# A change to a kernel

A Trainium2 kernel in Tile. Each change is traced through the code before it is run; then its result is given, and at the end why.

## The inputs

From the reference program:

~~~python
D_MODEL = 1024
BATCH = 1
SEQ = 256
DEPTH = 1
SB_WIDTH = D_MODEL // 2
SB_HEAD_DIM = 64
SB_HEADS = SB_WIDTH // SB_HEAD_DIM
SB_BLOCK = 128
HGRN_WIDTH = D_MODEL // 2
HGRN_HEAD_DIM = 128
HGRN_HEADS = HGRN_WIDTH // HGRN_HEAD_DIM
HGRN_CHUNK = 64
N_EXPERTS = 32
TOP_K = 4
D_FF = D_MODEL
SWIGLU_ALPHA = 1.702
SWIGLU_LIMIT = 7.0
EXPERT_BLOCK = 128
DEEPNORM_ALPHA = (2 * DEPTH) ** 0.25
DEEPNORM_BETA = (8 * DEPTH) ** -0.25
LN_EPS = 1e-5
RMS_EPS = 1e-6
IN_SPLITS = (SB_WIDTH, SB_WIDTH, SB_WIDTH, HGRN_WIDTH, HGRN_WIDTH, HGRN_WIDTH, HGRN_WIDTH, D_MODEL, D_MODEL)
IN_WIDTH = sum(IN_SPLITS)
GRID_W = 64
HEAD_DIM = 64
NA_HEADS = D_MODEL // 256
NA_WIDTH = NA_HEADS * HEAD_DIM
NA_KR_MAX = 8
NA_KC = 16
MLA_HEADS = D_MODEL // 128
MLA_NOPE = 64
MLA_ROPE = 32
MLA_V = 64
MLA_Q_RANK = 384
MLA_KV_RANK = 256
MLA_WIDTH = MLA_HEADS * MLA_V
ROPE_THETA = 10000.0
Q_BLOCK = 128
CONV_WIDTH = D_MODEL // 4
CONV_K = 3
D_MIX = NA_WIDTH + MLA_WIDTH + CONV_WIDTH
EPS = 1e-6
def setup_inputs(seed=0):
    out = dict(first_inputs(seed))
    for name, value in second_inputs(seed + 1).items():
        if name != "x":
            out[name + "_2"] = value
    return out
def setup_inputs(seed=0):
    import zlib
    import numpy as np
    out = dict(_drawn_inputs(seed))
    spreads = {}
    factors = {'hgrn_lb_logits': 8.0,
     'hgrn_norm_g': 6.514,
     'router_b': 6.779,
     'expert_b_up': 8.0,
     'expert_b_down': 8.0,
     'norm1_g_2': 3.602,
     'norm2_g_2': 3.8,
     'na_q_g_2': 8.0,
     'na_k_g_2': 8.0,
     'na_rpb_2': 8.0,
     'mla_q_a_g_2': 8.0,
     'mla_kv_a_g_2': 4.115,
     'mla_qn_g_2': 8.0,
     'mla_kn_g_2': 8.0,
     'mla_qr_g_2': 8.0,
     'mla_kr_g_2': 8.0,
     'conv_b_2': 64.0,
     'out_norm_g_2': 3.978}
    for name, (base, spread) in spreads.items():
        noise = np.random.default_rng([zlib.crc32(name.encode()), seed]).standard_normal(out[name].shape)
        drawn = base * np.exp(spread * noise) if base else spread * noise
        out[name] = __import__('jax').numpy.asarray(drawn.astype(out[name].dtype))
    for name, factor in factors.items():
        out[name] = (out[name] * factor).astype(out[name].dtype)
    return out
~~~

## The kernel

This version passes the check below. Parts that the changes do not touch are left out, as marked.

~~~python
import math
from contextlib import ExitStack, contextmanager
import numpy as np
import concourse.bass as bass
import concourse.tile as tile
from concourse import mybir
from concourse._compat import with_exitstack
F32 = mybir.dt.float32
F32R = mybir.dt.float32r
I32 = mybir.dt.int32
AF = mybir.ActivationFunctionType
OP = mybir.AluOpType
PSUM = bass.MemoryType.PSUM
P = 128
T = 256
D = 1024
# ... lines 17 to 21 left out
NE = 32
CAP = 64
def _const_blocks():
# ... lines 25 to 27 left out
    b["ident"] = (s == t)
# ... lines 29 to 32 left out
    for l in range(NL):
        same = (s >> l) == (t >> l)
        levels.append(same & np.where((t >> l) & 1, s <= t, s > t))
        smask.append(((t >> l) == (s >> l) + 1) & (((s >> l) & 1) == 0))
# ... lines 37 to 49 left out
    for k, v in b.items():
        v = np.asarray(v, np.float32)
        out.append(v)
        at[k] = (off, v.shape[1])
        off += v.shape[1]
    return np.ascontiguousarray(np.concatenate(out, 1)), at
# ... lines 56 to 62 stand in the diff
    _o += _w
NCOL = _o
def pack_cols(I):
    def c(a):
        return np.ascontiguousarray(np.asarray(a).reshape(-1, P).T)
    def rows(*parts):
        v = np.concatenate([np.asarray(p).reshape(-1) for p in parts])
        return np.concatenate([v, np.zeros(P - v.size, v.dtype)]).reshape(P, 1)
    nq, nk = np.asarray(I["na_q_g_2"])[0], np.asarray(I["na_k_g_2"])[0]
# ... lines 72 to 78 stand in the diff
def spread_rpb(rpb):
    i = np.arange(64)
    dc = np.clip(i[None, :] - i[:, None] + 15, 0, 30)
    return np.ascontiguousarray(np.asarray(rpb)[0][:, 4:11][:, :, dc].transpose(2, 0, 1, 3))
class Env:
    pass
# ... lines 85 to 94 stand in the diff
    split_into(nc, hi, lo, src, hi_eng, lo_eng)
    return hi, lo
def split_into(nc, hi, lo, src, hi_eng="act", lo_eng="dve"):
    if hi_eng == "act":
        nc.scalar.activation(hi, src, AF.Copy)
    elif hi_eng == "dve":
        nc.vector.tensor_copy(hi, src)
    else:
        nc.gpsimd.tensor_copy(hi, src)
    e = nc.vector if lo_eng == "dve" else nc.gpsimd
    e.tensor_tensor(lo, src, hi, op=OP.subtract)
# ... lines 106 to 110 left out
def after(tc, *insts):
    with ExitStack() as ctx:
        for i in insts:
            ctx.enter_context(tc.issue_after(i.ins))
        yield
def setup(ctx, tc, A):
    nc = tc.nc
    E = Env()
    E.nc, E.tc = nc, tc
    E.w2, E.turn = None, 0
    E.w = ctx.enter_context(tc.tile_pool(name="w", bufs=NW))
    E.c = ctx.enter_context(tc.tile_pool(name="c", bufs=1))
    nc.scalar.preload_act_table_set("natural_log_exp_and_others")
    E.ident = E.c.tile([P, P], F32, name="ident")
    nc.sync.dma_start(E.ident, A["consts"][:, 0:P])
    E.cols = E.c.tile([P, NCOL], F32, name="cols")
    nc.sync.dma_start(E.cols, A["cols"])
    return E
def colv(E, name, i=0, n=1, r=slice(None)):
    o = COL[name][0] + i
    return E.cols[r, o:o + n]
def unit(E, src):
# ... lines 133 to 139 left out
    u = pool.tile(list(src.shape), F32, name=name)
    nc.sync.dma_start(u, src)
    return u
class Weights:
    def __init__(self, E, pool, srcs):
        self.E, self.pool, self.srcs, self.at, self.done, self.units = E, pool, srcs, 0, [], []
# ... lines 146 to 158 stand in the diff
        assert str(src) == str(self.srcs[i])
        self.at += 1
        self.ahead(i + 2)
        return self.done[i]
def row_bcast(E, pool, src, n, name, **kw):
    t = pool.tile([P, n], F32, name=name, **kw)
    E.nc.sync.dma_start(t, bass.AP(tensor=src.tensor, offset=src.offset, ap=[[0, P], [1, n]]))
    return t
class LayerNorm:
    def __init__(self, E, tm):
        self.E, self.tm = E, tm
        self.st = tm.tile([P, 2, 4, 6], F32, name="lnst", bufs=1)
    def chunk(self, h, i):
        for a in range(2):
            self.E.nc.vector.bn_stats(self.st[:, a, i], h[:, a, i * 256:(i + 1) * 256])
    def scales(self):
        nc, tm = self.E.nc, self.tm
        mv = tm.tile([P, 2, 2], F32, name="lnmv", bufs=1)
        rs = tm.tile([P, 2, 2], F32, name="lnrs", bufs=1)
        for a in range(2):
            nc.vector.bn_aggr(mv[:, a], self.st[:, a].rearrange("p a b -> p (a b)"))
        rsqrt(nc, rs[:, 0], mv[:, :, 1], 1e-5, rs[:, 1])
        self.mu, self.rs, self.nrs = mv[:, :, 0], rs[:, 0], rs[:, 1]
        nc.vector.tensor_scalar(self.nrs, self.rs, -1.0, None, op0=OP.mult)
    def normal(self, h, a, c):
        self.E.nc.vector.tensor_scalar(h[:, a, c], h[:, a, c], self.mu[:, a:a + 1], self.rs[:, a:a + 1],
                                       op0=OP.subtract, op1=OP.mult)
def phase_a(E, A, open_h1, experts):
    nc, tc = E.nc, E.tc
    with ExitStack() as ctx:
        al = ctx.enter_context(tc.tile_pool(name="al", bufs=1))
        sp2 = ctx.enter_context(tc.tile_pool(name="asp", bufs=4))
        tm = ctx.enter_context(tc.tile_pool(name="atm", bufs=2))
        pp = ctx.enter_context(tc.tile_pool(name="aps", bufs=2, space=PSUM))
# ... lines 193 to 202 left out
        wsplit = Weights(E, sp2, order)
        xsrc = A["x"][0].rearrange("(a p) d -> p a d", p=P)
        w0src = order[0].rearrange("(k p) c -> p k c", p=P)
        x = E.w.tile([P, 2, D], F32, name="u")
# ... lines 207 to 213 left out
        def turn_x(c):
            ps = pp.tile([P, 2, T], F32, name="one")
            for j in range(2):
                for a in range(2):
                    nc.tensor.transpose(ps[:, j, a * P:(a + 1) * P], x[:, a, (c + j) * P:(c + j + 1) * P], E.ident)
            split_into(nc, xTh[:, c:c + 2], xTl[:, c:c + 2], ps)
# ... lines 220 to 223 left out
        pf0 = pp.tile([P, 2, T], F32, name="pj")
        w0s = None
        for i in range(4):
            turn_x(2 * i)
            if i == 0:
                w0s = wsplit.split(w0, 8, 2)
                wsplit.units.append(w0)
                wsplit.done.append(w0s)
                wsplit.at = 1
# ... lines 233 to 235 left out
        wsplit.ahead(2)
        for k in (6, 7):
            mm_n(pf0, w0s, k)
        def proj_t(col):
            w = wsplit(win[:, col:col + 256])
            ps = pp.tile([P, 2, T], F32, name="pj")
# ... lines 242 to 245 left out
        def proj_n(col):
            w = wsplit(win[:, col:col + 256])
            ps = pp.tile([P, 2, T], F32, name="pj")
# ... lines 249 to 251 left out
        def sigm(e, ps):
            nc.scalar.activation(e, ps, AF.Exp, scale=-1.0)
# ... lines 254 to 267 left out
        ps = pp.tile([P, 4, P], F32, name="one")
# ... lines 269 to 475 left out
        def mod_step(n=1):
            for _ in range(n):
                M.step_sum(al2, pp, "one")
# ... lines 479 to 486 left out
            pss = [pp.tile([P, 2, T], F32, name="pj") for _ in range(2)]
# ... lines 488 to 499 left out
        for i in range(2):
# ... lines 501 to 506 left out
            if i == 0:
                x = unit(E, xsrc)
                ln = LayerNorm(E, tm)
# ... lines 510 to 515 left out
        X = experts()
# ... lines 517 to 538 left out
            ps = pp.tile([P, 2, T], F32, name="pj")
# ... lines 540 to 554 left out
        ps = pp.tile([P, 2, NE], F32, name="pj")
# ... lines 556 to 562 left out
def transpose_rows(E, pp, src, dst, tag, copy):
    nc = E.nc
    for c in range(0, 8, 2):
        ps = pp.tile([P, 2, T], F32, name=tag)
        for j in range(2):
            for a in range(2):
                nc.tensor.transpose(ps[:, j, a * P:(a + 1) * P], src[:, a, (c + j) * P:(c + j + 1) * P], E.ident)
        copy(dst, c, ps)
# ... lines 571 to 573 left out
        self.E, self.A, self.wup, self.wdn = E, A, A["expert_w_up"][0], A["expert_w_down"][0]
# ... lines 575 to 599 left out
        nc, E = self.E.nc, self.E
        nc.vector.tensor_tensor(self.grw, self.rw, colv(E, "l1g", 0, 8)[:, :, None].to_broadcast([P, 8, NE]),
                                op=OP.mult)
        ps = pp.tile([P, 2, NE], F32, name=tag)
# ... lines 604 to 606 left out
            nc.tensor.matmul(ps[:, 1], colv(E, "l1b", k).to_broadcast([P, P]), self.rw[:, k], start=False,
                             stop=(k == 7))
# ... lines 609 to 647 left out
    ps = pp.tile([P, 3, NE], F32, name="t")
# ... lines 649 to 671 left out
def phase_b(E, A, X, acc):
    nc, tc = E.nc, E.tc
    up_u, dn_u, bup, it = X.up_u, X.dn_u, X.bup, X.it
    with ExitStack() as ctx:
        b1 = ctx.enter_context(tc.tile_pool(name="b1", bufs=1))
        pp = ctx.enter_context(tc.tile_pool(name="bps", bufs=1, space=PSUM))
# ... lines 678 to 684 left out
        rp = octx.enter_context(tc.tile_pool(name="brt", bufs=1))
# ... lines 686 to 690 left out
        def scale_acc():
            lng = row_bcast(E, rp, A["ln1_g"], D, "lng")
            lnb = row_bcast(E, rp, A["ln1_b"], D, "lnb")
            for t in (lng, lnb):
                nc.scalar.activation(t, t, AF.Copy, scale=ALPHA)
            for a in range(2):
                e = nc.vector if a == 0 else nc.gpsimd
                e.tensor_tensor(acc[:, a], acc[:, a], lng, op=OP.mult)
                e.tensor_tensor(acc[:, a], acc[:, a], lnb, op=OP.add)
        def late():
            with after(tc, *sw_last, last_dg[0]):
# ... lines 702 to 704 left out
        def b_down():
            gT = b1.tile([NE, T], F32, name="gT")
            ps = pp.tile([P, 2, P], F32, name="t")
            for a in range(2):
                nc.tensor.transpose(ps[:NE, a], gates[:, a], E.ident)
            nc.scalar.activation(gT, ps[:NE], AF.Copy)
# ... lines 711 to 718 left out
        def prep_x(g):
# ... lines 720 to 730 left out
            for c in range(0, 8, 2):
# ... lines 732 to 740 left out
                for j in range(2):
                    g_, b_ = colv(E, "l1g", c + j), colv(E, "l1b", c + j)
                    if j == 0:
                        nc.scalar.activation(xg[:, c + j], ps[:, j], AF.Identity, bias=b_, scale=g_)
# ... lines 745 to 748 left out
        def prep_g(g):
            dg = Dm[g]
            for e in range(2):
                ps = pp.tile([P, 2, T], F32, name="t")
                for ee in range(2):
                    for a in range(2):
                        nc.tensor.transpose(ps[:, ee, a * P:(a + 1) * P],
                                            dg[:, a, 2 * e + ee].rearrange("p i s -> p (i s)"), E.ident)
                G = tm.tile([P, 2, T], F32, name="G", bufs=4)
                nc.scalar.activation(G, ps, AF.Copy)
                Gs[4 * g + 2 * e], Gs[4 * g + 2 * e + 1] = G[:, 0], G[:, 1]
        acts = {}
        def up(e):
# ... lines 762 to 764 left out
            sel_e = E.ident[0:NE, e:e + 1].to_broadcast([NE, CAP])
# ... lines 766 to 776 left out
        def dn(e):
            act = acts.pop(e)
            ps = pp.tile([P, 4, P], F32, name="t")
            for b in range(2):
                for j in range(2):
                    nc.tensor.transpose(ps[:, 2 * b + j], act[:, b, j * P:(j + 1) * P], E.ident)
            aT = tm.tile([P, 4, P], F32, name="aT")
            nc.scalar.activation(aT, ps, AF.Copy)
            y = pp.tile([P, 512], F32, name="y")
            for c in range(8):
                b, i, j = c // 4, (c // 2) % 2, c % 2
                for oh in range(2):
                    nc.tensor.matmul(y[oh * 64:(oh + 1) * 64], aT[:, 2 * b + j, i * 64:(i + 1) * 64],
                                     dn_u[e][c // 2][:, c % 2, oh * 512:(oh + 1) * 512], start=(c == 0), stop=(c == 7))
            ys = tm.tile([P, 512], F32, name="ys")
            nc.scalar.activation(ys, y, AF.Copy)
# ... lines 793 to 799 stand in the diff
        prep_x(0)
        ps = up(0)
        scale_acc()
        overflow(E, A, X, rp, pp, R, acc)
        octx.close()
        loaded = load_late(E, A, b1)
        tm = ctx.enter_context(tc.tile_pool(name="btm", bufs=2))
# ... lines 807 to 809 left out
        for e in range(1, NE + 1):
            if e == 2:
                late()
            if e < NE:
# ... lines 814 to 821 left out
def swiglu(nc, tm, ps, shape, n=""):
    g = tm.tile(shape, F32, name="swg" + n, bufs=1)
    s = tm.tile(shape, F32, name="sws" + n, bufs=1)
    l = tm.tile(shape, F32, name="swl" + n, bufs=1)
    act = tm.tile(shape, F32, name="act" + n)
    sl = (slice(None),) * (len(shape) - 1)
    nc.vector.tensor_scalar(g, ps[sl + (slice(0, None, 2),)], 7.0, None, op0=OP.min)
    sg = nc.scalar.activation(s, g, AF.Sigmoid, scale=1.702)
# ... lines 830 to 833 left out
def overflow(E, A, X, b1, pp, R, acc):
    nc, tc = E.nc, E.tc
    wup, wdn, bup = A["expert_w_up"][0], A["expert_w_down"][0], A["expert_b_up"][0]
    it = b1.tile([P, NE], F32, name="ite")
    nc.gpsimd.iota(it, pattern=[[1, NE]], base=0, channel_multiplier=0, allow_small_or_imprecise_dtypes=True)
# ... lines 839 to 842 left out
    with ExitStack() as ctx:
        tm = ctx.enter_context(tc.tile_pool(name="otm", bufs=1))
        with tc.If(nc.values_load(R.flag[0:1, 0:1], min_val=0, max_val=1) > 0):
            idr = tm.tile([P, P], F32R, name="idr")
            nc.scalar.activation(idr, E.ident, AF.Copy)
            hT = tm.tile([P, 8, T], F32, name="hT")
            for k in range(8):
# ... lines 850 to 854 left out
                nc.scalar.activation(hT[:, k], ps[:, 0], AF.Identity, bias=colv(E, "l1b", k), scale=colv(E, "l1g", k))
            with tc.For_i(0, NE, 1) as e:
                nc.vector.tensor_scalar(at, at, 1.0, None, op0=OP.add)
                for a in range(2):
                    w8 = tm.tile([P, NE], F32, name="w8")
# ... lines 860 to 864 left out
                    for b in range(2):
# ... lines 866 to 869 left out
                        for k in range(8):
                            u = tm.tile([P, D], F32, name="ou")
                            nc.sync.dma_start(u, wup[bass.ds(e, 1), k * P:(k + 1) * P, b * D:(b + 1) * D]
# ... lines 873 to 878 left out
                        for j in range(4):
                            nc.tensor.transpose(ps[:, j], act[:, j // 2, (j % 2) * P:(j % 2 + 1) * P], E.ident)
                        nc.scalar.activation(aT[:, 4 * b:4 * b + 4], ps, AF.Copy)
                    ys = [pp.tile([P, 512], F32, name=n) for n in ("y", "c")]
                    for c in range(8):
                        u = tm.tile([P, D], F32, name="ou")
# ... lines 885 to 890 left out
def load_late(E, A, tmp):
    nc = E.nc
    o, w = CAT["grp"]
    E.grp = E.late.tile([P, w], F32, name="kgrp")
# ... lines 895 to 905 left out
    E.bias = E.late.tile([P, 2, 4, T], F32, name="nabias")
# ... lines 907 to 912 left out
def prep_c(E, tmp, loaded):
# ... lines 914 to 921 left out
    E.cs = E.late.tile([P, 2, 2, 16], F32, name="cossin")
    magic = 1.5 * 2.0 ** 23
    c1 = 6.28125
    c2 = np.float32(2 * math.pi - c1)
    c2 = float((c2.view(np.uint32) & np.uint32(0xFFFFF000)).view(np.float32))
# ... lines 927 to 938 left out
    E.ropeC = E.late.tile([P, 2, 2, 32], F32, name="ropeC")
    E.ropeS = E.late.tile([P, 2, 2, 32], F32, name="ropeS")
# ... lines 941 to 946 left out
def prep_sin(E):
    nc = E.nc
    last = nc.scalar.activation(E.cs, E.cs, AF.Sin)
# ... lines 950 to 955 left out
def prep_mod(E, A):
    nc = E.nc
    E.mod = E.c.tile([P, 48], F32, name="mod")
    E.cact = E.c.tile([P, 8], F32, name="cact")
    e = E.c.tile([P, 8], F32, name="cacte")
    cv = colv(E, "c", 0, 8)
    nc.scalar.activation(e, cv, AF.Exp, scale=-1.0)
    nc.vector.tensor_scalar(e, e, 2.0 ** 62, None, op0=OP.min)
    nc.scalar.activation(e, e, AF.Ln, bias=1.0)
    nc.scalar.activation(e, e, AF.Exp, scale=-1.0)
    nc.vector.tensor_mul(E.cact, cv, e)
    E.one = E.c.tile([P, 1], F32, name="one1")
    nc.vector.memset(E.one, 1.0)
def prep_bias(E, loaded):
    ok = loaded[3]
    for a in range(2):
        b = E.bias[:, a].rearrange("p h (j w) -> p (h j) w", j=4)
        for i, op in ((0, OP.mult), (1, OP.add)):
            E.nc.gpsimd.tensor_tensor(b, b, ok[:, None, i * 64:(i + 1) * 64].to_broadcast([P, 16, 64]), op=op)
class Modulation:
    def __init__(self, E, A, thirds, rows):
        self.E, self.w, self.rows = E, A["w_ada_2"][0], rows
        self.todo = [(j, k) for j in thirds for k in range(8)]
    def load(self):
        if not self.todo:
            return None
        self.j, self.k = j, k = self.todo.pop(0)
        return unit(self.E, self.w[k * P:(k + 1) * P, j * 2048:(j + 1) * 2048])
    def step_sum(self, pool, pp, tag):
        nc, E = self.E.nc, self.E
        u = self.load()
# ... lines 987 to 989 left out
        if k == 0:
            self.acc = pool.tile([P, 2048], F32, name="moda")
            nc.scalar.activation(self.acc, u, AF.Copy, scale=E.cact[:, 0:1])
        else:
            nc.scalar.activation(u, u, AF.Copy, scale=E.cact[:, k:k + 1])
# ... lines 995 to 1001 left out
    def step_mm(self, pm, pp, tag):
        nc, E = self.E.nc, self.E
        u = self.load()
# ... lines 1005 to 1007 left out
        if k == 0:
            self.ps = pm.tile([P, 512], F32, name="modp")
# ... lines 1010 to 1014 left out
    def turn(self, src, pp, tag):
        nc, E, j = self.E.nc, self.E, self.j
        row = self.rows("modr")
        nc.gpsimd.memset(row, 0.0)
        for i in range(4):
            nc.scalar.activation(row[32 * i:32 * i + 1], src[32 * i:32 * i + 1], AF.Copy)
        ps = pp.tile([P, 4, P], F32, name=tag)
        for b in range(4):
            nc.tensor.transpose(ps[:, b], row[:, b * P:(b + 1) * P], E.ident)
        v = lambda t: t.rearrange("p (i b) -> p i b", b=4)
        nc.vector.tensor_tensor(v(E.mod[:, j * 16:(j + 1) * 16]), ps[:, :, 0:128:32].rearrange("p b i -> p i b"),
                                v(colv(E, "bada", j * 16, 16)), op=OP.add)
def phase_c(E, A, x1, out, tap):
    nc, tc = E.nc, E.tc
    with ExitStack() as ctx:
        c1 = ctx.enter_context(tc.tile_pool(name="c1", bufs=1))
        sp2 = ctx.enter_context(tc.tile_pool(name="csp", bufs=4))
        x1T = c1.tile([P, 8, T], F32, name="x1T")
        hTh = c1.tile([P, 8, T], F32R, name="hTh")
        hTl = c1.tile([P, 8, T], F32R, name="hTl")
# ... lines 1035 to 1044 left out
        wsplit = Weights(E, sp2, order)
        ab = c1.tile([P, 2, 8], F32, name="ab")
        def scale_ab(i):
            nc.vector.scalar_tensor_tensor(ab[:, i], E.mod[:, 8 + 24 * i:16 + 24 * i], 1.0,
                                           colv(E, "n1g" if i == 0 else "n2g", 0, 8), op0=OP.add, op1=OP.mult)
        scale_ab(0)
        mod = E.mod
        with ExitStack() as ctx2:
            c2 = ctx2.enter_context(tc.tile_pool(name="c2", bufs=1))
            tm = ctx2.enter_context(tc.tile_pool(name="ctm", bufs=2))
            pp = ctx2.enter_context(tc.tile_pool(name="cps", bufs=1, space=PSUM))
            pj_ctx = ctx2.enter_context(ExitStack())
            pj = pj_ctx.enter_context(tc.tile_pool(name="cpj", bufs=3, space=PSUM))
            pm_ = pj_ctx.enter_context(tc.tile_pool(name="cpm", bufs=1, space=PSUM))
            M = Modulation(E, A, (1, 2), lambda n: tm.tile([P, 512], F32, name=n, tag="gsq", bufs=3))
# ... lines 1060 to 1094 stand in the diff
                for k in range(8):
                    for a in range(2):
                        ts = slice(a * P, (a + 1) * P)
                        mm3(nc, ps[:, a], (hTh[:, k, ts], hTl[:, k, ts]), w(k, slice(0, 256)), k + a == 0, k + a == 8)
                return ps
            def proj_t(col):
                w = wsplit(win[:, col:col + 256])
                ps = pj.tile([P, 2, T], F32, name="pj")
                for k in range(8):
                    for j in range(2):
                        mm3(nc, ps[:, j], w(k, slice(j * P, (j + 1) * P)), (hTh[:, k], hTl[:, k]),
                            k + j == 0, k + j == 8)
                return ps
            def head_t(src, dst, width, heads, g, n):
                for h in range(0, heads, 2):
                    ps = pj.tile([P, 2, T], F32, name="pj")
                    for j in range(2):
                        for a in range(2):
                            nc.tensor.transpose(ps[:width, j, a * P:(a + 1) * P],
                                                src[:, a, (h + j) * width:(h + j + 1) * width], E.ident)
                    nc.scalar.activation(dst[:n, h:h + 2], ps[:n], AF.Copy, scale=g)
            def bc(r, n):
                return r[:, :, :, None].to_broadcast([P, 2, r.shape[2], n])
            gq = c2.tile([P, 1], F32, name="gq")
            nc.vector.tensor_scalar(gq, colv(E, "naq"), 0.125, None, op0=OP.mult)
            qn = c2.tile([P, 2, T], F32, name="qn")
            kn = c2.tile([P, 2, T], F32, name="kn")
            vna = c2.tile([P, 2, T], F32, name="vna")
            raw = c2.tile([P, 2, 768], F32, name="raw")
            ch = c2.tile([P, 5, T], F32R, name="ch", tag="mh")
            cl = c2.tile([P, 5, T], F32R, name="cl", tag="ml")
            vm = c2.tile([P, 2, 512], F32, name="vm", tag="lng")
            kc = c2.tile([P, 2, 8, 96], F32, name="kc")
            qc = c2.tile([P, 2, 8, 96], F32, name="qc")
            k3 = c2.tile([96, 8, T], F32, name="k3")
            q3 = c2.tile([96, 8, T], F32, name="q3")
            X = mybir.AxisListType.X
            def qk_norm(col):
                ps = proj_n(col)
                sq = tm.tile([P, 2, T], F32, name="gsq", bufs=3)
                nc.scalar.activation(sq, ps, AF.Square)
                st = tm.tile([P, 3, 2, 4], F32, name="st4")
                nc.vector.tensor_reduce(st[:, 0], sq.rearrange("p a (h d) -> p a h d", d=64), op=OP.add, axis=X)
                rsqrt(nc, st[:, 1], st[:, 0], 1e-6, st[:, 2], 1.0 / 64)
                nc.vector.tensor_tensor(sq.rearrange("p a (h d) -> p a h d", d=64),
                                        ps.rearrange("p a (h d) -> p a h d", d=64), bc(st[:, 1], 64), op=OP.mult)
                return sq
            def c_raw(i):
                nc.scalar.activation(raw[:, :, i * 256:(i + 1) * 256], proj_n(768 + i * 256), AF.Copy)
            def rope(dst, x, heads, i):
# ... lines 1145 to 1150 left out
                nc.vector.tensor_tensor(dst, x, y, op=OP.add)
            def c_norm():
                ss = tm.tile([P, 3, 2, 3], F32, name="css", bufs=1)
                parts = ((0, 384), (384, 640), (640, 672))
                for i, (c0, c1_) in enumerate(parts):
                    for a in range(2):
                        sq = tm.tile([P, 2, T], F32, name="gsq", bufs=3)
                        n = c1_ - c0
                        nc.scalar.activation(sq.rearrange("p a b -> p (a b)")[:, :n], raw[:, a, c0:c1_], AF.Square,
                                             scale=n ** -0.5, accum_out=ss[:, 0, a, i:i + 1])
                rsqrt(nc, ss[:, 1], ss[:, 0], 1e-6, ss[:, 2])
                for i, (c0, c1_) in enumerate(parts):
# ... lines 1163 to 1168 left out
            def c_t(js):
                for j in js:
                    ps = pj.tile([P, 2, T], F32, name="pj")
                    for a in range(2):
                        nc.tensor.transpose(ps[:, 0, a * P:(a + 1) * P], raw[:, a, j * P:(j + 1) * P], E.ident)
                    g = colv(E, "qag", j) if j < 3 else colv(E, "kvag", j - 3)
                    nc.scalar.activation(ch[:, j], ps[:, 0], AF.Copy, scale=g)
                    nc.vector.scalar_tensor_tensor(cl[:, j], ps[:, 0], g, ch[:, j], op0=OP.mult, op1=OP.subtract)
            def ukv(w, a):
                ts = slice(a * P, (a + 1) * P)
                for i in range(2):
                    ps = pj.tile([P, 4, P], F32, name="pj")
# ... lines 1181 to 1183 left out
                    nc.scalar.activation(vm[:, a, i * 256:(i + 1) * 256].rearrange("p (h d) -> p h d", d=64),
                                         ps[:, :, 64:], AF.Copy)
                    sq = tm.tile([P, 4, 64], F32, name="gsq", bufs=3)
                    nc.scalar.activation(sq, ps[:, :, :64], AF.Square)
                    st = tm.tile([P, 3, 4], F32, name="st5")
                    nc.vector.tensor_reduce(st[:, 0], sq, op=OP.add, axis=X)
# ... lines 1190 to 1193 left out
            def uq(hh):
                w = wsplit(wuq[:, hh * 384:(hh + 1) * 384])
                h4 = slice(4 * hh, 4 * hh + 4)
                for a in range(2):
                    ts = slice(a * P, (a + 1) * P)
                    pq = pj.tile([P, 512], F32, name="pj")
# ... lines 1200 to 1204 left out
                    st = tm.tile([P, 3, 2, 4], F32, name="st4")
# ... lines 1206 to 1216 left out
            def mix_norm(c, src):
# ... lines 1218 to 1220 left out
                def rest():
                    pm = pp.tile([P, 512], F32, name="t")
                    nc.tensor.matmul(pm[:, :T], E.grp, sq, start=True, stop=True)
                    rs = tm.tile([P, T], F32, name="mrs", bufs=1)
                    rsqrt(nc, rs, pm[:, :T], 1e-6, sq)
                    nc.vector.scalar_tensor_tensor(m, src, colv(E, "ong", c), rs, op0=OP.mult, op1=OP.mult)
                    split_into(nc, mh[:, c], ml[:, c], m)
                return rest
            cx = c2.tile([P, 2, T], F32, name="cx", tag="raw")
            cb = c2.tile([P, 2, T], F32, name="cb")
            cu = c2.tile([P, 2, T + 2], F32, name="cu", tag="lnb")
            def conv_a():
                nc.scalar.activation(cx, proj_t(1440), AF.Copy)
            def conv_b():
                nc.scalar.activation(cb, proj_t(1696), AF.Copy)
            def conv_c():
# ... lines 1237 to 1239 left out
                for j in range(2):
                    m = mix[:, 6 + j]
                    cw = lambda i: colv(E, "convw", 2 * i + j)
                    nc.vector.tensor_scalar(m, cu[:, j, 0:T], cw(0), colv(E, "convb", j), op0=OP.mult, op1=OP.add)
                    nc.vector.scalar_tensor_tensor(m, cu[:, j, 1:T + 1], cw(1), m, op0=OP.mult, op1=OP.add)
                    nc.vector.scalar_tensor_tensor(m, cu[:, j, 2:T + 2], cw(2), m, op0=OP.mult, op1=OP.add)
                    nc.vector.tensor_mul(m, m, cb[:, j])
                    rests.append(mix_norm(6 + j, m))
# ... lines 1248 to 1253 left out
            mod_step(2)
            c_t((3, 4, 0))
            nk = qk_norm(256)
            mod_step(2)
            c_t((1, 2))
            head_t(nq, qn, P, 2, gq, P)
            wkv = wsplit(wkv_)
            ukv(wkv, 0)
            mod_step()
            head_t(nk, kn, P, 2, colv(E, "nak"), P)
            ukv(wkv, 1)
            mod_step()
            uq(0)
            nc.scalar.activation(vna, proj_n(512), AF.Copy)
            mod_step()
            uq(1)
            mod_step()
            head_t(kc.rearrange("p a h d -> p a (h d)"), k3, 96, 8, colv(E, "kcat", r=slice(0, 96)), 96)
            rope(qc[:, :, :, 64:96], qr, 8, 0)
            PR, PV = {}, {}
            def score(i):
                ps = pp.tile([P, 2, T], F32, name="s", bufs=2)
                if i < 4:
                    hp, r = i // 2, slice((i % 2) * 64, (i % 2) * 64 + 64)
                    for a in range(2):
                        nc.tensor.matmul(ps[:, a], qn[r, hp, a * P:(a + 1) * P], kn[r, hp], start=(a == 0), stop=(a == 1))
                    s = tm.tile([P, 2, T], F32, name="sb", tag="gsq", bufs=3)
                    nc.vector.tensor_tensor(s, ps, E.bias[:, :, i], op=OP.add)
                    scale = 1.0
                else:
                    h = i - 4
                    for a in range(2):
                        nc.tensor.matmul(ps[:, a], q3[:, h, a * P:(a + 1) * P], k3[:, h], start=(a == 0), stop=(a == 1))
                    s, scale = ps, 96.0 ** -0.5
                pr = tm.tile([P, 2, T], F32, name="pr")
                st = tm.tile([P, 2, 2], F32, name="ast")
                nc.vector.tensor_reduce(st[:, 0], s, op=OP.max, axis=X, negate=True)
                if scale != 1.0:
                    nc.vector.tensor_scalar(st[:, 0], st[:, 0], scale, None, op0=OP.mult)
                for a in range(2):
                    nc.scalar.activation(pr[:, a], s[:, a], AF.Exp, bias=st[:, 0, a:a + 1], scale=scale,
                                         accum_out=st[:, 1, a:a + 1])
                nc.vector.reciprocal(st[:, 1], st[:, 1])
                for a in range(2):
                    nc.vector.tensor_scalar(pr[:, a], pr[:, a], st[:, 1, a:a + 1], None, op0=OP.mult)
                PR[i] = pr
            def turn(i):
                pt = pp.tile([P, 2, T], F32, name="t")
                for b in range(2):
                    for a in range(2):
                        nc.tensor.transpose(pt[:, b, a * P:(a + 1) * P], PR[i][:, a, b * P:(b + 1) * P], E.ident)
                pT = tm.tile([P, 2, T], F32, name="pT")
                nc.scalar.activation(pT, pt, AF.Copy)
                PV[i] = pT
            def weigh(i):
                if i % 2 == 0:
                    PV["o"] = pp.tile([P, 512], F32, name="o")
                po = PV["o"][(i % 2) * 64:(i % 2) * 64 + 64, :T]
                v, h = (vna, i) if i < 4 else (vm, i - 4)
                for b in range(2):
                    nc.tensor.matmul(po, v[:, b, h * 64:h * 64 + 64], PV[i][:, b], start=(b == 0), stop=(b == 1))
                if i % 2:
# ... lines 1316 to 1322 stand in the diff
                for k in range(2):
                    for c in range(8):
                        mm3(nc, wacc[c // 2][:, c % 2], w(k, slice(c * P, (c + 1) * P)), (mh[:, c0 + k], ml[:, c0 + k]),
                            first and k + c % 2 == 0, False)
            def open_wacc():
                pj_ctx.close()
                wp = ctx2.enter_context(tc.tile_pool(name="cwo", bufs=1, space=PSUM))
                wacc.extend(wp.tile([P, 2, T], F32, name=f"wo{i}") for i in range(4))
            later = []
            fill = {
# ... lines 1333 to 1339 stand in the diff
            }
            score(0)
            score(1)
            for i in range(12):
                if i in fill:
                    fill[i]()
                if i < 4:
                    mod_step()
# ... lines 1348 to 1351 left out
                later = weigh(i)
                for f in due:
                    f()
            for f in later:
                f()
# ... lines 1357 to 1363 stand in the diff
            for c in range(8):
                ps = wacc[c // 2][:, c % 2]
                for k in range(2):
                    mm3(nc, ps, w(k, slice(c * P, (c + 1) * P)), (mh[:, 4 + k], ml[:, 4 + k]), False, k + c % 2 == 2)
                if c % 2:
                    for cc in (c - 1, c):
                        nc.vector.scalar_tensor_tensor(x1T[:, cc], wacc[cc // 2][:, cc % 2], mod[:, 16 + cc:17 + cc],
                                                       x1T[:, cc], op0=OP.mult, op1=OP.add)
                        nc.scalar.activation(sqs[:, cc], x1T[:, cc], AF.Square)
            for c in range(8):
                nc.tensor.matmul(pm[:, :T], m1024, sqs[:, c], start=(c == 0), stop=(c == 7))
            r2 = c2.tile([P, T], F32, name="r2", tag="cb")
            rsqrt(nc, r2, pm[:, :T], 1e-6, sqs[:, 0])
# ... lines 1377 to 1384 stand in the diff
            c3 = ctx2.enter_context(tc.tile_pool(name="c3", bufs=1))
            tm = ctx2.enter_context(tc.tile_pool(name="dtm", bufs=2))
            ah = c3.tile([P, 22, T], F32R, name="ah")
            al = c3.tile([P, 22, T], F32R, name="al")
            with tc.tile_pool(name="dps", bufs=2, space=PSUM) as pp:
                for i in range(11):
                    pss = []
                    for base in (0, FF):
                        w = wsplit(wgu[:, base + i * 256:base + (i + 1) * 256])
                        ps = pp.tile([P, 2, T], F32, name="gu%d" % (base > 0))
                        for k in range(8):
                            for j in range(2):
                                mm3(nc, ps[:, j], w(k, slice(j * P, (j + 1) * P)), (hTh[:, k], hTl[:, k]),
                                    k + j == 0, k + j == 8)
                        pss.append(ps)
# ... lines 1400 to 1402 left out
                    split_into(nc, ah[:, 2 * i:2 * i + 2], al[:, 2 * i:2 * i + 2], s)
            with tc.tile_pool(name="eps", bufs=1, space=PSUM) as pp:
                pd = [pp.tile([P, 2, T], F32, name=f"pd{i}") for i in range(4)]
                for i in range(11):
                    w = wsplit(wd[i * 256:(i + 1) * 256, :])
                    for k in range(2):
                        kk = 2 * i + k
                        for c in range(8):
                            mm3(nc, pd[c // 2][:, c % 2], w(k, slice(c * P, (c + 1) * P)), (ah[:, kk], al[:, kk]),
                                kk + c % 2 == 0, kk + c % 2 == 22)
                o = c3.tile([P, 2, D], F32, name="o")
                for c in range(8):
                    nc.vector.scalar_tensor_tensor(x1T[:, c], pd[c // 2][:, c % 2], mod[:, 40 + c:41 + c], x1T[:, c],
                                                   op0=OP.mult, op1=OP.add)
                for a in range(2):
                    for c in range(0, 8, 4):
                        ps = pp.tile([P, 4, P], F32, name="t", bufs=2)
                        for j in range(4):
                            nc.tensor.transpose(ps[:, j], x1T[:, c + j, a * P:(a + 1) * P], E.ident)
                        nc.scalar.activation(o[:, a, c * P:(c + 4) * P], ps.rearrange("p a b -> p (a b)"), AF.Copy)
                    nc.sync.dma_start(out[0, a * P:(a + 1) * P, :], o[:, a])
_SMALL = ("hgrn_norm_g", "c_2", "norm1_g_2", "norm2_g_2", "na_q_g_2", "na_k_g_2", "mla_q_a_g_2", "mla_kv_a_g_2",
          "mla_qn_g_2", "mla_qr_g_2", "mla_kn_g_2", "mla_kr_g_2", "conv_w_2", "conv_b_2", "out_norm_g_2", "b_ada_2",
          "na_rpb_2", "ln1_g", "ln1_b")
_INS = ["x", "w_in", "hgrn_lb_logits", "w_branch_sb", "w_branch_hgrn", "w_out", "ln1_g", "ln1_b", "router_w",
        "router_b", "expert_w_up", "expert_b_up", "expert_w_down", "expert_b_down", "ln2_g", "ln2_b", "positions_2",
        "w_ada_2", "w_in_2", "mla_w_uq_2", "mla_w_ukv_2", "w_out_2", "w_gu_2", "w_down_2"]
@with_exitstack
def kernel_body(ctx, tc, A, out):
    nc = tc.nc
    E = setup(ctx, tc, A)
    prep_mod(E, A)
    wctx = ExitStack()
    X = []
    def open_h1():
        acc = ctx.enter_context(tc.tile_pool(name="h1p", bufs=1, side="right")).tile([P, 2, D], F32, name="acc")
        X.append(wctx.enter_context(tc.tile_pool(name="bc", bufs=1, side="right")))
        E.w2 = wctx.enter_context(tc.tile_pool(name="w2", bufs=NW2, side="right"))
        return acc
    acc, X = phase_a(E, A, open_h1, lambda: Experts(E, A, X[0]))
    E.late = ctx.enter_context(tc.tile_pool(name="late", bufs=1))
    phase_b(E, A, X, acc)
    wctx.close()
    E.w2 = None
# ... lines 1447 to 1449 left out
def kernel(**inputs):
# ... lines 1451 to 1458 left out
    arrays, A = {}, {}
    for name, a in given.items():
        arrays[f"in_{name}_dram"] = a
        A[name] = nc.dram_tensor(f"in_{name}_dram", a.shape, mybir.dt.from_np(a.dtype), kind="ExternalInput").ap()
    out = nc.dram_tensor("out_0_dram", (1, T, D), F32, kind="ExternalOutput").ap()
# ... lines 1464 to 1467 left out
~~~

## The check

Each version is built for the chip and then run in the instruction-level simulator with its race detector on. The run must end, and the outputs must be finite and agree with the reference within bounds. A version can fail by a data race, a semaphore race, a deadlock, NaN or inf, wrong values, a read of memory that it has not written, or a refusal by the build. The simulator fills memory that was never written with NaN and refuses most reads of bytes that still belong to an earlier tile. Tile gives a tile its slot at its first write; tiles of one tag take their slots in the order in which the code first writes them, while other ready work may be reordered; a deadlock over slots is found when the kernel is built. The race detector takes semaphore waits and drains, with what follows from them, as order. Queue order serves between TensorE's matmuls and transposes, except in the row-tile case below; on another engine it does not order a compute instruction's write after an earlier compute instruction's read, whatever the distance. It also counts as data races, when nothing orders them, two engines on one PSUM bank and 32-partition quadrant, reads included; two matmuls from different row tiles of one tiling mode into one bank and quadrant; and two Pool instructions in which different Q7 cores both read or both write the same 16 partitions, the cores being counted from each operand's start partition. A wait on an engine's compute instruction covers its earlier compute instructions. Most reads of SBUF or PSUM bytes last written under another tensor's name are refused, padding included.

## Change 1, to the kernel above

~~~diff
--- before.py
+++ after.py
@@ -56,7 +56,7 @@
 CONSTS, CAT = _const_blocks()
 NSMALL = CAT["smask"][0]
 _COLS = [("hng", 4), ("c", 8), ("n1g", 8), ("n2g", 8), ("naq", 1), ("nak", 1), ("qag", 3), ("kvag", 2), ("qcat", 1),
-         ("kcat", 1), ("convw", 6), ("convb", 2), ("ong", 8), ("bada", 48), ("l1g", 8), ("l1b", 8)]
+         ("kcat", 1), ("convw", 6), ("convb", 2), ("ong", 8), ("bada", 48), ("l1g", 8), ("l1b", 8), ("l2g", 8), ("l2b", 8)]
 COL, _o = {}, 0
 for _n, _w in _COLS:
     COL[_n] = (_o, _w)
@@ -72,7 +72,8 @@
     cols = [c(I["hgrn_norm_g"]), c(I["c_2"]), c(I["norm1_g_2"]), c(I["norm2_g_2"]), rows(nq, nq), rows(nk, nk),
             c(I["mla_q_a_g_2"]), c(I["mla_kv_a_g_2"]), rows(I["mla_qn_g_2"], np.ones(32, np.float32)),
             rows(I["mla_kn_g_2"], np.ones(32, np.float32)), c(I["conv_w_2"]), c(I["conv_b_2"]), c(I["out_norm_g_2"]),
-            c(I["b_ada_2"]), c(I["ln1_g"]), c(I["ln1_b"])]
+            c(I["b_ada_2"]), c(I["ln1_g"]), c(I["ln1_b"]),
+            c(I["ln2_g"]), c(I["ln2_b"])]
     return np.ascontiguousarray(np.concatenate(cols, 1))
 def pack_rope(I):
     return np.ascontiguousarray(np.concatenate([np.asarray(I["mla_qr_g_2"]), np.asarray(I["mla_kr_g_2"])], 0))
@@ -85,10 +86,10 @@
 def rsqrt(nc, dst, ms, eps, t, scale=1.0):
     nc.vector.tensor_scalar(t, ms, scale, eps, op0=OP.mult, op1=OP.add)
     nc.scalar.activation(dst, t, AF.Ln)
-    nc.scalar.activation(dst, dst, AF.Exp, scale=-0.5)
+    last = nc.scalar.activation(dst, dst, AF.Exp, scale=-0.5)
     nc.vector.tensor_tensor(t, t, dst, op=OP.mult)
     nc.vector.scalar_tensor_tensor(t, t, -0.5, dst, op0=OP.mult, op1=OP.mult)
-    nc.vector.scalar_tensor_tensor(dst, t, 1.5, dst, op0=OP.add, op1=OP.mult)
+    return last, nc.vector.scalar_tensor_tensor(dst, t, 1.5, dst, op0=OP.add, op1=OP.mult)
 def split(nc, pool, src, tag, hi_eng="act", lo_eng="dve"):
     hi = pool.tile(list(src.shape), F32R, name=tag + "h")
     lo = pool.tile(list(src.shape), F32R, name=tag + "l")
@@ -146,13 +147,13 @@
     def load(self, n):
         while len(self.units) < min(n, len(self.srcs)):
             self.units.append(unit(self.E, self.srcs[len(self.units)].rearrange("(k p) c -> p k c", p=P)))
-    def ahead(self, n):
+    def ahead(self, n, lo_eng="dve"):
         self.load(n)
         while len(self.done) < min(n, len(self.srcs)):
             u = self.units[len(self.done)]
-            self.done.append(self.split(u, u.shape[1], (u.shape[1] + 1) // 2))
-    def split(self, u, kk, n):
-        parts = [split(self.E.nc, self.pool, u[:, i:min(i + n, kk)], "s") for i in range(0, kk, n)]
+            self.done.append(self.split(u, u.shape[1], (u.shape[1] + 1) // 2, lo_eng))
+    def split(self, u, kk, n, lo_eng="dve"):
+        parts = [split(self.E.nc, self.pool, u[:, i:min(i + n, kk)], "s", lo_eng=lo_eng) for i in range(0, kk, n)]
         return lambda k, c: tuple(t[:, k % n, c] for t in parts[k // n])
     def __call__(self, src):
         i = self.at
@@ -793,7 +794,7 @@
             for a in range(2):
                 for oh in range(2):
                     r = slice(oh * 64, (oh + 1) * 64)
-                    pc = pp.tile([P, 512], F32, name="c", bufs=1)
+                    pc = pp.tile([P, 512], F32, name="c" if e < NE - 1 else "cgty"[2 * a + oh])
                     nc.tensor.matmul(pc, Gs[e][r, a * P:(a + 1) * P], ys[r], start=True, stop=True)
                     c = slice(oh * 512, (oh + 1) * 512)
                     nc.vector.tensor_tensor(acc[:, a, c], acc[:, a, c], pc, op=OP.add)
@@ -1060,35 +1061,51 @@
             def mod_step(n=1):
                 for _ in range(n):
                     M.step_mm(pm_, pp, "t")
-            lng = row_bcast(E, c2, A["ln2_g"], D, "lng")
-            lnb = row_bcast(E, c2, A["ln2_b"], D, "lnb")
+            wsplit.load(1)
+            mod_step(2)
             ln = LayerNorm(E, tm)
             for i in range(4):
                 ln.chunk(x1, i)
             ln.scales()
-            for a in range(2):
-                e = nc.vector if a == 0 else nc.gpsimd
-                ln.normal(x1, a, slice(0, D))
-                for i in range(2):
-                    c = slice(i * 512, (i + 1) * 512)
-                    e.tensor_mul(x1[:, a, c], x1[:, a, c], lng[:, c])
-                    e.tensor_add(x1[:, a, c], x1[:, a, c], lnb[:, c])
-            if tap:
-                tap("x1", x1)
-            hn = c2.tile([P, 2, D], F32, name="hn", tag="mixT")
-            for a in range(2):
-                st = tm.tile([P, 3], F32, name="st")
-                nc.scalar.activation(hn[:, a], x1[:, a], AF.Square, accum_out=st[:, 0:1])
-                rsqrt(nc, st[:, 1:2], st[:, 0:1], 1e-6, st[:, 2:3], 1.0 / D)
-                nc.vector.tensor_scalar(hn[:, a], x1[:, a], st[:, 1:2], None, op0=OP.mult)
-            def ev(d, c, ps):
+            for i in range(2):
+                for a in range(2):
+                    ln.normal(x1, a, slice(i * 512, (i + 1) * 512))
+            m1024 = c2.tile([P, P], F32, name="m1024")
+            nc.gpsimd.memset(m1024, 1.0 / D)
+            sqs = c2.tile([P, 8, T], F32, name="sqs", tag="q3")
+            pm = pp.tile([P, 512], F32, name="t")
+            def mean_sq(c):
+                nc.scalar.activation(sqs[:, c:c + 2], x1T[:, c:c + 2], AF.Square)
+                for cc in (c, c + 1):
+                    nc.tensor.matmul(pm[:, :T], m1024, sqs[:, cc], start=(cc == 0), stop=(cc == 7))
+            for c in range(0, 8, 2):
+                ps = pj.tile([P, 2, T], F32, name="pj")
                 for j in range(2):
-                    h = tm.tile([P, T], F32, name="hev")
-                    nc.vector.tensor_scalar(h, ps[:, j], ab[:, 0, c + j:c + j + 1], mod[:, c + j:c + j + 1],
-                                            op0=OP.mult, op1=OP.add)
-                    split_into(nc, hTh[:, c + j], hTl[:, c + j], h)
-            mod_step(4)
-            transpose_rows(E, pj, hn, None, "pj", ev)
+                    for a in range(2):
+                        nc.tensor.transpose(ps[:, j, a * P:(a + 1) * P], x1[:, a, (c + j) * P:(c + j + 1) * P], E.ident)
+                for j in range(2):
+                    g, b = colv(E, "l2g", c + j), colv(E, "l2b", c + j)
+                    if j == 0:
+                        nc.scalar.activation(x1T[:, c + j], ps[:, j], AF.Identity, bias=b, scale=g)
+                    else:
+                        nc.vector.tensor_scalar(x1T[:, c + j], ps[:, j], g, b, op0=OP.mult, op1=OP.add)
+                if c:
+                    mean_sq(c - 2)
+            mean_sq(6)
+            mod_step(2)
+            wsplit.ahead(1, "pool")
+            r1 = c2.tile([P, T], F32, name="r1", tag="cb")
+            rsqrt(nc, r1, pm[:, :T], 1e-6, sqs[:, 0])
+            def shift_split(c, h, sh):
+                return (nc.scalar.activation(hTh[:, c], h, AF.Identity, bias=sh),
+                        nc.vector.scalar_tensor_tensor(hTl[:, c], h, sh, hTh[:, c], op0=OP.add, op1=OP.subtract))
+            for c in range(8):
+                h = tm.tile([P, T], F32, name="hev")
+                nc.vector.scalar_tensor_tensor(h, x1T[:, c], ab[:, 0, c:c + 1], r1, op0=OP.mult, op1=OP.mult)
+                done = shift_split(c, h, mod[:, c:c + 1])
+                if c == 4:
+                    with after(tc, *done):
+                        wsplit.ahead(2)
             def proj_n(col):
                 w = wsplit(win[:, col:col + 256])
                 ps = pj.tile([P, 2, T], F32, name="pj")
@@ -1316,7 +1333,6 @@
                     nc.vector.tensor_copy(mix[:, i // 2], PV["o"][:, :T])
                     return [mix_norm(i // 2, mix[:, i // 2])]
                 return []
-            m1024 = c2.tile([P, P], F32, name="m1024", tag="kn")
             wacc = []
             def w_out(c0, first=False):
                 w = wsplit(wo[c0 * P:(c0 + 2) * P, :])
@@ -1333,7 +1349,6 @@
                 0: conv_a, 1: conv_b,
                 2: lambda: head_t(qc.rearrange("p a h d -> p a (h d)"), q3, 96, 8, colv(E, "qcat", r=slice(0, 96)), 96),
                 3: lambda: later.extend(conv_c()),
-                4: lambda: transpose_rows(E, pj, x1, x1T, "pj", lambda d, c, ps: nc.scalar.activation(d[:, c:c + 2], ps, AF.Copy)),
                 6: lambda: (open_wacc(), w_out(6, True)),
                 7: lambda: w_out(0),
                 10: lambda: w_out(2),
@@ -1357,7 +1372,6 @@
             if tap:
                 tap("mix", mix)
             scale_ab(1)
-            nc.vector.memset(m1024, 1.0 / D)
             sqs = c2.tile([P, 8, T], F32, name="sqs", tag="q3")
             w = wsplit(wo[4 * P:6 * P, :])
             pm = pp.tile([P, 512], F32, name="t")
@@ -1377,8 +1391,7 @@
             for c in range(8):
                 h = tm.tile([P, T], F32, name="hev")
                 nc.vector.scalar_tensor_tensor(h, x1T[:, c], ab[:, 1, c:c + 1], r2, op0=OP.mult, op1=OP.mult)
-                nc.vector.tensor_scalar(h, h, mod[:, 24 + c:25 + c], None, op0=OP.add)
-                split_into(nc, hTh[:, c], hTl[:, c], h)
+                shift_split(c, h, mod[:, 24 + c:25 + c])
             if tap:
                 tap("x2T", x1T)
         with ExitStack() as ctx2:
~~~

### Trace

1. The diff, in order.
 - `_COLS` and `pack_cols` gain `l2g` and `l2b`, 8 columns each.
 - `rsqrt` returns two instructions.
 - `ahead` and `split` gain `lo_eng`.
 - In `dn`, the last expert's `pc` takes tags "c", "g", "t", "y".
 - Phase C's LayerNorm 2 gain and bias and its RMS norm move to the transposed side: `lng`, `lnb` and `hn` go; `m1024`, an early `sqs` (tag "q3"), `pm` (tag "t"), `r1` (tag "cb") and `shift_split` come.
 - The tagged `m1024`, fill 4 and the late memset go.
 - The second modulation uses `shift_split`.

2. Columns. Both lists append in the same order, after `l1b`. `c(a)` turns 1024 values into [128, 8], column k holding features 128k to 128k+127. `colv(E, "l2g", c + j)` then gives feature p of block c+j on partition p, as the transposed layout needs. `E.cols` grows by 64 bytes per partition and one DMA fills all `NCOL` columns before any read. The body of `kernel` that calls `pack_cols` is left out; what dictionary it hands over is not visible, so no finding rests on it.

3. `rsqrt` and `lo_eng`. Existing callers ignore the return value. `split_into` picks `nc.gpsimd` for any `lo_eng` other than "dve"; the operands `lo`, `src`, `hi` are all SBUF tiles, so Pool's lack of PSUM access does not matter. The halves span 128 partitions and start at partition 0, so each core keeps its own 16 partitions. Closed.

4. `pc` tags. For e = 0..30 the tag is "c", and dropping `bufs=1` falls back to the pool's `bufs=1`. For e = 31 the pairs (a, oh) = (0,0), (0,1), (1,0), (1,1) give "c", "g", "t", "y". Could "t" or "y" still be held? `aT` copies the "t" tile and `ys` copies `y`, and both are emitted before the `pc` matmuls, so each release depends only on earlier work. Each bank is a separate tile, and `Gs[e][r]` with r at rows 0 or 64 makes different row tiles, which now land in different banks. That is the safe side of the rule. Where tag "g" is otherwise made lies in left-out lines; at worst it adds a bank, and the total cannot be formed here.

5. Modulation steps. Could `pm` on tag "t", with one slot, block `turn`, which also uses "t"? `pm` is first written in `mean_sq(0)` and last read in the first op of `rsqrt`. The steps before it are k = 0, 1, and those between are k = 2, 3. The printed `step_mm` passes `pp` and "t" on, and `turn` serves a finished third of eight k values; its exact guard is left out. The total stays 4 before the projections, as `mod_step(4)` had, then 2+2+1+1+1+1 and 4 in the loop: 16 = two thirds of eight. The eighth comes after `qk_norm(256)`, when `pm` has been read. No cycle appears.

6. The transposing loop. Trip c=0: four transposes into `ps`, [P, 2, 256] fp32, 2 KiB, one bank. Then ScalarE reads `ps[:, 0]` and VectorE reads `ps[:, 1]`: same bank, both readers. The Trainium skill's PSUM page counts read against read as a collision, so does anything order them? Both are accesses to one tile, and Tile serializes two engines on one bank within a tensor. Closed by that tracking. Trip c=2 then calls `mean_sq(0)`: Square of `x1T[:, 0:2]` and two matmuls, `start` at cc=0. Trip c=6 calls `mean_sq(4)`; the final `mean_sq(6)` sets `stop` at cc=7. The transposes interleaved with this group go to the "pj" banks, so the group's bits in `pm` survive.

7. Values. `m1024` is 1/1024 everywhere, written whole by the Pool memset, so every partition of `pm` holds the mean square of token t. `r1` is [P, 256], matching `x1T[:, c]`. Then h = x1T · (1+scale)·g · r1, and `shift_split` forms hi = round(h+sh) and lo = (h+sh) − hi: the old `hn*ab + mod` with its split. `ln.normal` covers both halves for both a before the transposes of those columns. `x1T` now holds gain and bias already, so removing fill 4's copy loses nothing; the residual update reads the same tensor.

8. Tags in `c2`. "q3" is first written by `sqs`, then `q3`, then the second `sqs`. The first `sqs` ends with `rsqrt` using `sqs[:, 0]` as scratch, whose write follows the matmul's read by a tracked dependency. `q3` is written for 96 partitions and declared with 96, so no old byte is read. "cb": `r1`, `cb`, `r2`, each finished before the next. "lng" and "lnb" remain as `vm` and `cu`. `vm` is 4 KiB as `lng` was; `cu` is 2064 bytes against 4096, which pays for the new 512-byte `m1024`. `m1024` now has its own slot, so its use by the later sum reads the same tensor's bytes.

9. Weight slots. `wsplit.load(1)` takes one unit; the modulation units behind it are consumed without it, and `ahead(1, "pool")` reads it afterwards. One weight is two halves, so `ahead(1)` takes two of the four "sh"/"sl" slots and `ahead(2)` the other two. The first `wsplit(...)` asks `ahead(2)` again, already satisfied. The second asks for the third weight, after the first projection's matmuls are emitted. The `after(tc, *done)` block adds edges to the c=4 split only, which depends on nothing inside the block. No circular wait.

10. `shift_split` late. `mod[:, 24 + c:25 + c]` is the same scalar as before. The rewrite of `hTh` after the projections is a tracked dependency. ACT writes and VectorE reads `hTh[:, c]` under Tile's semaphores.

11. Forecast. No fault follows from the printed lines. The riskiest new access is the ScalarE and VectorE pair reading one `ps` bank, closed by Tile's per-tensor bank ordering; next comes `pm` held on "t" across `mod_step(2)`, closed by the step count. The remaining doubt lies in the left-out uses of "g" and the caller of `pack_cols`. The version is expected to pass.

Verdict before the run: it passes the check (chance of passing: 80 in 100).

### Result

The version passed the check.

## Why change 1 passed

A near version read memory that it had not written, or went out of bounds:

~~~text
RuntimeError: Attempt to read data for sbuf tensor mod_66 (id: 8) accessed memory that's uninitialized
~~~

From that version to this one:

~~~diff
--- before.py
+++ after.py
@@ -87,8 +87,8 @@
     nc.vector.tensor_scalar(t, ms, scale, eps, op0=OP.mult, op1=OP.add)
     nc.scalar.activation(dst, t, AF.Ln)
-    nc.scalar.activation(dst, dst, AF.Exp, scale=-0.5)
+    last = nc.scalar.activation(dst, dst, AF.Exp, scale=-0.5)
     nc.vector.tensor_tensor(t, t, dst, op=OP.mult)
     nc.vector.scalar_tensor_tensor(t, t, -0.5, dst, op0=OP.mult, op1=OP.mult)
-    nc.vector.scalar_tensor_tensor(dst, t, 1.5, dst, op0=OP.add, op1=OP.mult)
+    return last, nc.vector.scalar_tensor_tensor(dst, t, 1.5, dst, op0=OP.add, op1=OP.mult)
 def split(nc, pool, src, tag, hi_eng="act", lo_eng="dve"):
     hi = pool.tile(list(src.shape), F32R, name=tag + "h")
@@ -1063,5 +1063,5 @@
                     M.step_mm(pm_, pp, "t")
             wsplit.load(1)
-            mod_step(3)
+            mod_step(2)
             ln = LayerNorm(E, tm)
             for i in range(4):
@@ -1093,14 +1093,18 @@
                     mean_sq(c - 2)
             mean_sq(6)
+            mod_step(2)
             wsplit.ahead(1, "pool")
             r1 = c2.tile([P, T], F32, name="r1", tag="cb")
             rsqrt(nc, r1, pm[:, :T], 1e-6, sqs[:, 0])
             def shift_split(c, h, sh):
-                nc.scalar.activation(hTh[:, c], h, AF.Identity, bias=sh)
-                nc.vector.scalar_tensor_tensor(hTl[:, c], h, sh, hTh[:, c], op0=OP.add, op1=OP.subtract)
+                return (nc.scalar.activation(hTh[:, c], h, AF.Identity, bias=sh),
+                        nc.vector.scalar_tensor_tensor(hTl[:, c], h, sh, hTh[:, c], op0=OP.add, op1=OP.subtract))
             for c in range(8):
                 h = tm.tile([P, T], F32, name="hev")
                 nc.vector.scalar_tensor_tensor(h, x1T[:, c], ab[:, 0, c:c + 1], r1, op0=OP.mult, op1=OP.mult)
-                shift_split(c, h, mod[:, c:c + 1])
+                done = shift_split(c, h, mod[:, c:c + 1])
+                if c == 4:
+                    with after(tc, *done):
+                        wsplit.ahead(2)
             def proj_n(col):
                 w = wsplit(win[:, col:col + 256])
~~~

The easiest place to break is the count of modulation steps. `Modulation(E, A, (1, 2), ...)` queues 2 × 8 = 16 loads, and each `mod_step` takes one. `turn` writes `E.mod[:, j * 16:(j + 1) * 16]`, so thirds 1 and 2 fill columns 16 to 31 and 32 to 47. The old code ran `mod_step(4)` up front. This version runs `mod_step(2)` before the LayerNorm and the added `mod_step(2)` after `mean_sq(6)`, still 4. The printed later calls give 2+2+1+1+1+1 = 8 and the loop `if i < 4` gives 4: 16 in all.

The near version had `mod_step(3)` and no `mod_step` directly after `mean_sq(6)`; with the same later 8 and 4 that makes 15. Third 2 then stops at its seventh load, and its `turn`, whose guard is left out, is not reached. Columns 32 to 47 of `mod` stay unwritten. The message names `mod_66` as uninitialized; it does not name the reader. It is likely `scale_ab(1)`, which reads `E.mod[:, 32:40]`, or else `mod[:, 40 + c:41 + c]`. The deciding rule comes from the check's statement and the message: most reads of never-written bytes are refused, this one among them. What a chip would read in those columns was not run.

The trace in hindsight. Step 5 decided it: its sum of 4, 2+2+1+1+1+1 and 4 to 16 recounts correctly, and the eighth step does come after `qk_norm(256)`. It used the sum to test a wait over tag "t", and did not say that a missing sixteenth step leaves `mod` columns unwritten; step 11 ranks the `ps` bank pair as riskiest instead. Steps 2, 4 and 5 rested partly on left-out lines: the caller of `pack_cols`, the use of tag "g", and the guard of `turn`. The result settles those doors for this build and simulator run.

To carry over. When a change moves or splits calls that each consume one item of a fixed work list, recount all the calls against the list's length, and check that the last item's write happens before the first read of what it fills.
